# A change to a kernel

A Trainium2 kernel in raw Bass. Each change is traced through the code before it is run; then its result is given, and at the end why.

## The inputs

From the reference program:

~~~python
D_MODEL = 1024
BATCH = 1
SEQ = 512
DEPTH = 1
DEC_BATCH = 1
DEC_SEQ = 64
PAST_LEN = 512
CHUNK = 64
N_META = 16
HEAD_DIM = 64
A_HEADS = 4
B_HEADS = 8
A_WIDTH = A_HEADS * 2 * HEAD_DIM
B_WIDTH = B_HEADS * HEAD_DIM
MIX_WIDTH = A_WIDTH + B_WIDTH
QKV_WIDTH = 3 * MIX_WIDTH
ROT_DIM = HEAD_DIM // 4
ROPE_THETA = 500000.0
Q_BLOCK = 128
N_KEYS = 128
N_EXPERTS = N_KEYS * N_KEYS
PEER_HEADS = 8
PEER_TOPK = 16
D_KEY = 256
TOKEN_BLOCK = 256
EPS = 1e-6
NEG_BIG = -1e30
kernel_name = 'hybrid_diffattn_stickbreak_peer_stream'
_drawn_inputs = setup_inputs
def setup_inputs(seed: int = 0) -> dict:
    key = jax.random.key(seed)
    ks = jax.random.split(key, 19)
    nrm = lambda k, shape, scale=1.0: jax.random.normal(k, shape, jnp.float32) * scale
    t_cache = N_META + PAST_LEN
    return {
        'x_prompt': nrm(ks[0], (BATCH, SEQ, D_MODEL)),
        'x_sample': nrm(ks[1], (DEC_BATCH, DEC_SEQ, D_MODEL)),
        'cache_a_k': nrm(ks[2], (DEPTH, DEC_BATCH, t_cache, A_HEADS, 2 * HEAD_DIM)),
        'cache_a_v': nrm(ks[3], (DEPTH, DEC_BATCH, t_cache, A_HEADS, 2 * HEAD_DIM)),
        'cache_b_k': nrm(ks[4], (DEPTH, DEC_BATCH, t_cache, B_HEADS, HEAD_DIM)),
        'cache_b_v': nrm(ks[5], (DEPTH, DEC_BATCH, t_cache, B_HEADS, HEAD_DIM)),
        'meta_tokens': nrm(ks[6], (N_META, D_MODEL)),
        'g_attn': 1.0 + nrm(ks[7], (DEPTH, D_MODEL), 0.02),
        'w_qkv': nrm(ks[8], (DEPTH, D_MODEL, QKV_WIDTH), D_MODEL ** -0.5),
        'diff_lambda': nrm(ks[9], (DEPTH, 4, HEAD_DIM), 0.1),
        'a_norm_g': 1.0 + nrm(ks[10], (DEPTH, 2 * HEAD_DIM), 0.02),
        'b_norm_g': 1.0 + nrm(ks[11], (DEPTH, HEAD_DIM), 0.02),
        'w_o': nrm(ks[12], (DEPTH, MIX_WIDTH, D_MODEL), MIX_WIDTH ** -0.5),
        'g_ffn': 1.0 + nrm(ks[13], (DEPTH, D_MODEL), 0.02),
        'w_peer_q': nrm(ks[14], (DEPTH, D_MODEL, PEER_HEADS * D_KEY), D_MODEL ** -0.5),
        'peer_sub_keys': nrm(ks[15], (DEPTH, 2, N_KEYS, D_KEY // 2), (D_KEY // 2) ** -0.5),
        'peer_u': nrm(ks[16], (DEPTH, N_EXPERTS, D_MODEL), D_MODEL ** -0.5),
        'peer_v': nrm(ks[17], (DEPTH, N_EXPERTS, D_MODEL), PEER_HEADS ** -0.5),
        'g_final': 1.0 + nrm(ks[18], (D_MODEL,), 0.02),
    }
def setup_inputs(seed=0):
    import zlib
    import numpy as np
    out = dict(_drawn_inputs(seed))
    spreads = {}
    factors = {'diff_lambda': 3.393,
     'a_norm_g': 3.286,
     'b_norm_g': 3.03,
     'g_ffn': 8.462,
     'g_final': 8.307}
    for name, (base, spread) in spreads.items():
        noise = np.random.default_rng([zlib.crc32(name.encode()), seed]).standard_normal(out[name].shape)
        drawn = base * np.exp(spread * noise) if base else spread * noise
        out[name] = __import__('jax').numpy.asarray(drawn.astype(out[name].dtype))
    for name, factor in factors.items():
        out[name] = (out[name] * factor).astype(out[name].dtype)
    return out
~~~

## The kernel

This version passes the check below. Parts that the changes do not touch are left out, as marked.

~~~python
from contextlib import ExitStack
import numpy as np
import concourse.bass as bass
from concourse import mybir
F32 = mybir.dt.float32
F32R = mybir.dt.float32r
U32 = mybir.dt.uint32
ALU = mybir.AluOpType
ACT = mybir.ActivationFunctionType
AX_X = mybir.AxisListType.X
P = 128
D = 1024
KC = D // P
N_META, SEQ, DEC, PAST = 16, 512, 64, 512
HD = 64
AH, BH = 4, 8
KP = N_META + SEQ
T = KP + DEC
TQ = SEQ + DEC
HQ = TQ // 2
HT = T // 2
CHUNK = 64
# ... lines 23 to 25 left out
NEG = -1e30
LOWEST = -3.0e38
N_QKV, N_WO, N_PQ = 24, 8, 16
B_WO = N_QKV
# ... lines 30 to 32 left out
QKV_TILES = list(range(12)) + list(range(20, 24)) + list(range(16, 20)) + list(range(12, 16))
ROPE_LAG = 2
VT_GROUPS = [(kt, 0) for kt in range(6)] + [(kt, 1) for kt in range(6)]
# ... lines 36 to 38 left out
ND = 384
# ... lines 40 to 57 left out
N_GB = ND // GB_TOK
# ... lines 59 to 69 left out
    return next(i for i in range(N_EXP) if along(STEP_LINE, i + 1) > n)
# ... lines 71 to 88 left out
C_ID, C_TRI, C_ONE, C_SEL, C_ROT, C_MASK, C_NEG, C_IOTA = (P * n for n in range(8))
C_IOTA16 = 8 * P
# ... lines 91 to 97 stand in the diff
K_ROWS = [128, 128, 128, 128, 80]
Q_FROM = [0, 112, 240, 368, 496]
# ... lines 100 to 102 left out
UNITS = [
# ... lines 104 to 106 left out
    (0, [(128, 0, 512)]),
]
# ... lines 109 to 114 stand in the diff
    [("p", 1, 0, 400)],
    [("p", 0, 0, 512)],
]
def bass_hybrid_step(nc, x_t, consts, tables, gains, lam_p, cache_k, cache_v, cache_vt, w_tiles, sub_keys,
# ... lines 119 to 121 left out
    h_dram = nc.dram_tensor("residual", (TQ, D), F32).ap()
    with ExitStack() as ctx:
        base = [16512]
        def at(name, shape, dt, off):
            return nc.alloc_sbuf_tensor_at(name, shape, dt, offset=off)
        def fixed(name, shape, dt=F32):
# ... lines 128 to 132 left out
        def sem(name):
            return ctx.enter_context(nc.semaphore(name))
# ... lines 135 to 137 left out
        gn = fixed("gn", [P, G_W])
# ... lines 139 to 141 left out
        stat = fixed("stat", [P, 16])
# ... lines 143 to 145 left out
        w_hi = fixed("w_hi", [P, 2, KC, P], F32R)
        w_lo = fixed("w_lo", [P, 2, KC, P], F32R)
        m0_off = base[0]
        m0_hi = fixed("m0_hi", [P, KC, T], F32R)
        m0_lo = fixed("m0_lo", [P, KC, T], F32R)
        region = base[0]
        assert region <= 229344 - 121472
        off = region
        qkv = at("qkv", [P, 24, T], F32, off)
        off += 24 * T * 4
        v_nat = at("v_nat", [P, 5, 1024], F32, off)
# ... lines 157 to 160 left out
        rtmp = at("rtmp", [P, T], F32, off)
        vs_t = at("vs_t", [P, 8, 80], F32, off + T * 4)
# ... lines 163 to 168 stand in the diff
        off += 2 * T * 4
        assert off <= 229344
        nsq = at("nsq", [P, 2, T], F32, norm_off)
        nrs = at("nrs", [P, T], F32, norm_off + 2 * T * 4)
        ntmp = at("ntmp", [P, 2, T], F32, norm_off + 4 * T * 4)
        sq_sum = at("sq_sum", [P, T], F32, norm_off + 3 * T * 4)
        n1_off = region + 24 * T * 4
# ... lines 176 to 182 stand in the diff
        log_lo = at("log_lo", [P, 2, B_COLS], F32R, off)
        off += 2 * B_COLS * 4
        t_abs = at("t_abs", [P, 3, 512], F32, off)
        off += 6144
        t_pos = at("t_pos", [P, 2, 512], F32, off)
# ... lines 188 to 196 stand in the diff
        ring = [at(f"ring{k}", [P, D], F32, ring_off[k]) for k in range(RING_V)]
        raw_u = [raw[:, 0], raw[:, 1]] + [at(f"raw{k}", [P, KC, P], F32, region + 8192 + 4096 * (k - 2))[:] for k in (2, 3)]
        mq_hi = at("mq_hi", [P, KC, TQ], F32R, region)
        mq_lo = at("mq_lo", [P, KC, TQ], F32R, region + KC * TQ * 4)
        g_st = at("g_st", [P, 2, P, GB_TOK], F32, region + 16384)
        junk = at("junk", [P, D], F32, region + 32768)
        sc_off = region + 36864
# ... lines 204 to 216 left out
        off = norm_off + 6 * T * 4
# ... lines 218 to 256 left out
        act_in = [at(f"act_in{k}", [P, 4, ND], F32, o)
                  for k, o in enumerate((sc_off + 24576, sc_off + 30720, norm_off + 6 * T * 4 + 4608))]
        acc = at("acc", [P, 2, 2, D], F32, region + 16384)
        h_fin = at("h_fin", [P, 5, D], F32, sc_off)
        sq_out = at("sq_out", [P, D], F32, sc_off + 20480)
        b_half = at("b_half", [P, D], F32, region + 32768)
        ss = at("ss", [P, 16], F32, xh_off + 16384)
        ps = ctx.enter_context(nc.psum_tensor("ps", [P, 8, 512], F32))
        psf = ps[:].rearrange("p b n -> p (b n)")
        ident, tri = cst[:, C_ID:C_ID + P], cst[:, C_TRI:C_TRI + P]
        ones, sel = cst[:, C_ONE:C_ONE + P], cst[:, C_SEL:C_SEL + N_HEADS * KC]
        rot, mask = cst[:, C_ROT:C_ROT + P], cst[:, C_MASK:C_MASK + P]
# ... lines 269 to 276 stand in the diff
        w_split = sem("w_split")
# ... lines 278 to 284 stand in the diff
        rot_done, rope_step, rope_done = sem("rot_done"), sem("rope_step"), sem("rope_done")
        lam_in_s = sem("lam_in_s")
        samples_copied = sem("samples_copied")
# ... lines 288 to 290 left out
        b_cum, b_prob, b_av, b_out = sem("b_cum"), sem("b_prob"), sem("b_av"), sem("b_out")
        a_s, a_max, a_neg, a_prob = sem("a_s"), sem("a_max"), sem("a_neg"), sem("a_prob")
        a_step, a_w, a_t, a_wt, a_o, a_out = (sem("a_step"), sem("a_w"), sem("a_t"), sem("a_wt"), sem("a_o"),
                                              sem("a_out"))
# ... lines 295 to 318 left out
        y_stored = sem("y_stored")
        block = ctx.enter_context(nc.Block())
# ... lines 321 to 326 stand in the diff
        ring_slots, last_use, landings = [], [None] * RING_V, [0] * RING_V
        for op in range(N_OPS):
# ... lines 329 to 339 left out
        def _(sp):
            sp.sem_inc(w_split, 2)
# ... lines 342 to 344 left out
            sp.dma_start(gn[:], gains).then_inc(consts_in, 16)
# ... lines 346 to 447 left out
        def _(pool):
# ... lines 449 to 451 left out
            pool.dma_start(k_cache[:, :, 0:KP], cache_k).then_inc(caches_in, 16)
            pool.dma_start(vs_t[:, :, 0:N_META], cache_vt).then_inc(caches_in, 16)
            pool.dma_start(v_cache[:, 1], cache_v[:, :, 512:1024]).then_inc(caches_in, 16)
            pool.wait_ge(tables_in, 16)
            for c in range(8):
                pool.wait_ge(rot_done, c + 1)
                nc.gpsimd.tensor_tensor(qkv[:, c, :], qkv[:, c, :], tab[:, 0, :], MULT).then_inc(cos_done, 1)
            pool.wait_ge(rope_done, 8)
            nc.gpsimd.tensor_copy(k_cache[:, 0:4, KP:T], qkv[:, 4:8, KP:T]).then_inc(samples_copied, 1)
            pool.dma_start(kv_out[0], qkv[:, 4:8, :]).then_inc(ak_stored, 16)
            pool.wait_ge(free_qkv, 4 + 2 * 12)
            nc.gpsimd.tensor_copy(vs_t[:, 0:4, N_META:80], qkv[:, 8:12, KP:T]).then_inc(samples_copied, 1)
            pool.wait_ge(free_qkv, 4 + 2 * 16)
            nc.gpsimd.tensor_copy(vs_t[:, 4:8, N_META:80], qkv[:, 20:24, KP:T]).then_inc(samples_copied, 1)
            pool.wait_ge(free_qkv, 4 + 2 * 20)
            nc.gpsimd.tensor_copy(k_cache[:, 4:8, KP:T], qkv[:, 16:20, KP:T]).then_inc(samples_copied, 1)
            pool.wait_ge(free_qkv, 4 + 2 * N_QKV)
            pool.wait_ge(vt_done, 12)
            pool.dma_start(v_cache[:, 0], cache_v[:, :, 0:512]).then_inc(va_cache_in, 16)
            pool.wait_ge(kv_stored, 48)
            pool.wait_ge(ak_stored, 16)
            pool.wait_ge(a_out, 5 * AH)
            pool.dma_start(subk[:], sub_keys).then_inc(subk_in, 16)
            pool.wait_ge(norm_sems["n2"]["lo"], KC)
            pool.dma_start(g_bc[:], g_rows[0, :].partition_broadcast(P)).then_inc(bc_in, 16)
            for s, (table, blk, k) in enumerate(OPS):
# ... lines 478 to 481 left out
                slot, _, before = ring_slots[s]
                if before is not None:
                    pool.wait_ge(gath_used, before + 1)
                if before is None and slot >= RING_U:
# ... lines 486 to 490 left out
        def _(pe):
            pe.sem_inc(half_done, 4)
            def tile(n, slot, k, free, hi, lo, col, width, after=None, chunk=None, beside=None):
                pe.wait_ge(w_split, n + 3)
                for h in range(2):
                    pe.wait_ge(free, k * 2 + h + 1)
                    c0 = col + h * width
                    m = 0
                    for kc in range(KC):
                        if chunk is not None and h == 0:
                            chunk(kc)
                        for w, x in ((w_hi, hi), (w_hi, lo), (w_lo, hi)):
                            mm = nc.tensor.matmul(ps[:, 2 * slot + h, 0:width], w[:, slot, kc, :],
                                                  x[:, kc, c0:c0 + width], start=(m == 0), stop=(m == 23))
                            m += 1
                            if m == 24:
                                mm.then_inc(half_done, 1)
                            if after is not None:
# ... lines 509 to 523 stand in the diff
                    o = 512 * bank + P * b
                    mm = nc.tensor.matmul(psf[:, o:o + m], factor(b, m), ident[0:m, 0:m], start=True, stop=True)
                mm.then_inc(factored[name], 1)
            def split_of(name):
                return lambda kc: pe.wait_ge(norm_sems[name]["lo"], kc + 1)
            def stat(name, squares, w):
                pe.wait_ge(norm_sems[name]["added"], KC - 1)
                for b in range(5):
                    m = min(P, w - P * b)
                    mm = nc.tensor.matmul(ps[0:m, 4, b:b + 1], squares[:, P * b:P * b + m], ones[:, 0:1],
# ... lines 534 to 542 left out
            def turn_values(i):
                kt, s = VT_GROUPS[i]
# ... lines 545 to 565 left out
                    pe.wait_ge(norm_sems["n1"]["rs"], 2)
                    spread("n1", 6, T, 1, lambda b, m: nrs1[0:m, b:b + 1].broadcast_to((m, P)))
                tile(n, n % 2, n, free_qkv, m0_hi, m0_lo, 0, HT, chunk=split_of("n1") if n == 0 else None,
                     after=(lambda m: stat("n1", sq_sum1, T).then_inc(norm_sems["n1"]["sum"], 1) if m == 23 else None)
                     if n == 1 else None, beside=beside_tile(n))
# ... lines 571 to 580 left out
            def b_sums(idx):
# ... lines 582 to 596 left out
                else:
                    for _, kt, o, n in GROUPS[u]:
# ... lines 599 to 603 left out
                        nm, m0 = (P - 16, 16) if kt == 0 else (P, 0)
                        mm = add(ident_r[:], negm_r[:, m0:m0 + nm], P, o, nm)
                mm.then_inc(b_cum, 1)
            def b_values(idx):
                h, u = idx // 4, idx % 4
                r = 64 * (h % 2)
                pe.wait_ge(b_prob, idx + 1)
                if idx == 0:
                    pe.wait_ge(vt_taken, 12)
                if u == 0 and h >= 1:
                    pe.wait_ge(b_out, h)
                vc = 512 + 64 * h
                for kind, kt, o, n in GROUPS[u]:
                    rows = K_ROWS[kt]
                    if kind == "s":
                        v = v_cache[:, 1, kt, 64 * h:64 * h + 64] if kt < 4 else vs4[0:80, vc:vc + 64]
                        dst, start = ps[r:r + 64, 7, 0:64], kt == 0
                    else:
                        v = v_nat[0:rows, kt, vc:vc + 64]
                        dst, start = ps[r:r + 64, 6, Q_FROM[kt]:512], kt == 4
# ... lines 624 to 629 stand in the diff
                    if s == 0:
                        pe.wait_ge(caches_in, 48)
                        pe.wait_ge(samples_copied, 4)
# ... lines 633 to 637 left out
                    if s >= 6:
                        pe.wait_ge(b_prob, s - 5)
                    for k, (kind, kt, o, n) in enumerate(GROUPS[s % 4]):
                        mm = qk(s // 4, kind, kt, ps[0:K_ROWS[kt], s % 6, o:o + n], k == 0)
# ... lines 642 to 668 stand in the diff
                pe.wait_ge(a_w, idx + 1)
                if idx >= 1:
                    pe.wait_ge(a_wt, idx)
                for kt in range(full):
                    nc.tensor.transpose(ps[:, 4, kt * rows:(kt + 1) * rows], w_a[0:rows, idx % 2, kt * P:(kt + 1) * P],
                                        ident[0:rows, 0:rows])
                nc.tensor.transpose(ps[0:part, 5, 0:rows], w_a[0:rows, idx % 2, full * P:full * P + part],
                                    ident[0:rows, 0:rows]).then_inc(a_t, 1)
            def a_values(idx):
# ... lines 678 to 683 stand in the diff
                    r = P if kt < full else part
                    if i < 4:
# ... lines 686 to 695 stand in the diff
                if idx >= 1:
# ... lines 697 to 723 stand in the diff
                    pe.wait_ge(sc_taken, hp - 1)
                for t in range(4):
# ... lines 726 to 728 left out
                nc.tensor.matmul(ps[r:r + 64, 6, P * (hp % 2):P * (hp % 2) + P], q_t[:, hp % 2, 4 * P:TQ],
                                 subk[:, hp % 2, :], start=True, stop=True).then_inc(sc_done, 1)
            pe.wait_ge(subk_in, 16)
            for u in range(N_PQ):
                slot = u % 2
                pe.wait_ge(w_split, B_PQ + u + 3)
                for h in range(2):
                    pe.wait_ge(free_pq, 2 * u + h + 1)
                    for kc in range(KC):
                        if u == 0 and h == 0:
                            pe.wait_ge(mq_lo_done, kc + 1)
                        for j, (w, x) in enumerate(((w_hi, mq_hi), (w_hi, mq_lo), (w_lo, mq_hi))):
                            mm = nc.tensor.matmul(ps[:, 2 * slot + h, 0:HQ], w[:, slot, kc, :],
# ... lines 742 to 747 left out
                                         skip_group_check=True).then_inc(norm_sems["n2"]["sum"], 1)
# ... lines 749 to 757 left out
            pe.wait_ge(norm_sems["n2"]["lo"], KC)
# ... lines 759 to 809 left out
            for i in range(N_EXP):
                if i in SPLIT:
# ... lines 812 to 814 left out
                    for t in range(3):
                        for n, (p, v) in enumerate(((p_hi, v_hi), (p_hi, v_lo), (p_lo, v_hi))):
                            for h in range(2):
                                mm = nc.tensor.matmul(ps[:, 2 + 2 * t + h, :], p[:, q % 3, t * P:(t + 1) * P],
                                                      v[q % 2][:, 512 * h:512 * h + 512],
                                                      start=(i == 0 and n == 0), stop=False)
                    mm.then_inc(v_done, 1)
# ... lines 822 to 824 left out
                for t in range(3):
                    for h in range(2):
                        mm = nc.tensor.matmul(ps[:, 2 + 2 * t + h, :], act_in[i // 4 % 3][:, i % 4, t * P:(t + 1) * P],
                                              v_buf[i % V_SLOTS][:, 512 * h:512 * h + 512],
                                              start=False, stop=(i == N_EXP - 1))
                mm.then_inc(v_done, 1)
        @block.scalar
        def _(act):
            def hi_part(n, slot, k):
# ... lines 834 to 852 stand in the diff
            for c in range(KC):
                act.wait_ge(x_in[c], 16)
                nc.scalar.mul(m0_hi[:, c, :], xh[:, c, :], gn[:, G_ATTN + c:G_ATTN + c + 1]).then_inc(n1["hi"], 1)
                if c == 1:
                    hi_part(0, 0, 1)
            for c in range(KC):
                if c >= 2:
                    act.wait_ge(n1["added"], c - 1)
                nc.scalar.square(nsq1[:, c % 2, :], xh[:, c, :]).then_inc(n1["sq"], 1)
                if c == 3:
                    hi_part(1, 1, 1)
            act.wait_ge(n1["sum"], 1)
            for m, o, n in ((P, 0, 4), (T - 4 * P, 4, 1)):
                nc.scalar.activation(nrs1[0:m, o:o + n], ps[0:m, 4, o:o + n], ACT.Sqrt, bias=eps[0:m],
                                     scale=1.0 / D).then_inc(n1["std"], 1)
# ... lines 868 to 891 left out
            for s in range(4 * BH + B_LAG + 3):
# ... lines 893 to 899 left out
                if 0 <= done < 4 * BH:
# ... lines 901 to 906 left out
                    e.then_inc(b_prob, 1)
                if s < 4 * BH:
# ... lines 909 to 914 left out
                    for rows, o, n in UNITS[s % 4][1]:
                        t = t_abs[0:rows, s % 3, o:o + n]
                        e = nc.scalar.activation(t, t, ACT.Ln, bias=1.0)
                    e.then_inc(b_ln, 1)
                if 1 <= s <= 4 * BH:
# ... lines 920 to 922 left out
                        act.wait_ge(b_cum, 4 * (h - 1))
                    for rows, o, n in UNITS[u][1]:
# ... lines 925 to 930 stand in the diff
                    rows, w = (P, 144 + P * i) if i < 4 else (64, T)
                    for m in range(2):
# ... lines 933 to 939 stand in the diff
                    h, i = (s - 2) // 5, (s - 2) % 5
                    rows = A_SHAPE[i][0]
                    q0 = N_META + P * i if i < 4 else KP
                    act.wait_ge(a_o, s - 1)
                    nc.scalar.copy(qkv[:, 8 + h, q0:q0 + rows], ps[:, 6 + s % 2, 0:rows]).then_inc(a_out, 1)
                if 1 <= s <= NA:
                    rows, full, part = A_SHAPE[(s - 1) % 5]
# ... lines 947 to 967 stand in the diff
                if c >= 2:
                    act.wait_ge(norm_sems["n2"]["added"], c - 1)
                nc.scalar.square(nsq[:, c % 2, 0:TQ], x).then_inc(norm_sems["n2"]["sq"], 1)
            for u in range(N_WO):
                hi_part(B_WO + u + 1, (u + 1) % 2, (B_WO + u + 1) // 2 + 1)
                if u >= 1:
                    act.wait_ge(free_wo, 4 + 2 * u)
                    residual_highs(u - 1)
            act.wait_ge(free_wo, 4 + 2 * N_WO)
# ... lines 977 to 993 left out
                        act.wait_ge(norm_sems["n2"]["sum"], 1)
                        nc.scalar.activation(nrs[:, 0:5], ps[:, 4, 0:5], ACT.Sqrt, bias=eps,
                                             scale=1.0 / D).then_inc(norm_sems["n2"]["std"], 1)
# ... lines 997 to 999 left out
                        act.wait_ge(norm_sems["n2"]["x"], c + 1)
                        nc.scalar.copy(md_hi[:, c], ntmp[:, c % 2, 0:ND]).then_inc(norm_sems["n2"]["hi"], 1)
# ... lines 1002 to 1089 left out
            for n, (b, m) in enumerate(FIN):
# ... lines 1091 to 1094 left out
                nc.scalar.activation(ss[0:m, 8 + n:9 + n], ss[0:m, n:n + 1], ACT.Sqrt, bias=eps[0:m],
                                     scale=1.0 / D).then_inc(y_std, 1)
        @block.vector
        def _(dve):
            TT, TS = nc.vector.tensor_tensor, nc.vector.tensor_scalar
# ... lines 1100 to 1125 stand in the diff
                if c >= 2:
                    dve.wait_ge(n["added"], c - 1)
                TT(total[:, 0:w], squares[:, 0, 0:w] if c == 1 else total[:, 0:w], squares[:, c % 2, 0:w],
                   ADD).then_inc(n["added"], 1)
            def lambdas():
                dve.wait_ge(lam_in_s, 16)
                lp = lam_in[:].rearrange("p (a b d) -> p a b d", a=2, b=2)
                TT(lp[:, :, 0, :], lp[:, :, 0, :], lp[:, :, 1, :], MULT).then_inc(lam_step, 1)
                dve.wait_ge(lam_step, 1)
                nc.vector.tensor_reduce(lam[:, 0:2], lp[:, :, 0, :], AX_X, ADD).then_inc(lam_step, 1)
                dve.wait_ge(lam_exp, 1)
                TT(lam[:, 4:5], lam[:, 3:4], lam[:, 2:3], SUB).then_inc(lam_step, 1)
                dve.wait_ge(lam_step, 3)
                TS(lam[:, 5:6], lam[:, 4:5], -LAM_INIT, None, ADD).then_inc(lam_step, 1)
                TS(gn[:, G_A:G_A + 1], gn[:, G_A:G_A + 1], 1.0 - LAM_INIT, None, MULT).then_inc(lam_step, 1)
                dve.wait_ge(lam_step, 5)
            dve.wait_ge(consts_in, 32)
            n1 = norm_sems["n1"]
# ... lines 1144 to 1203 left out
            def b_second(idx):
# ... lines 1205 to 1213 left out
                for rows, o, n, m0 in masks:
                    t = t_abs[0:rows, idx % 3, o:o + n]
                    last = TT(t, t, mask[0:rows, m0:m0 + n], MULT)
                last.then_inc(b_log, 1)
            def b_third(idx):
                h, u = idx // 4, idx % 4
                dve.wait_ge(b_hi, idx + 1)
                for rows, o, n in UNITS[u][1]:
                    part = slice(UNITS[u][0] + o, UNITS[u][0] + o + n)
                    last = TT(log_lo[0:rows, h % 2, part], t_abs[0:rows, idx % 3, o:o + n],
                              log_hi[0:rows, h % 2, part].bitcast(F32), SUB)
                last.then_inc(b_lo, 1)
            b_first(0)
            for idx in range(4 * BH):
                if idx + 1 < 4 * BH:
                    b_first(idx + 1)
                if idx >= 1:
                    b_third(idx - 1)
# ... lines 1232 to 1238 stand in the diff
                k_step += 1
                dve.wait_ge(a_step, k_step)
            def a_greatest(idx):
                i = idx % 5
                rows, w = (P, 144 + P * i) if i < 4 else (64, T)
# ... lines 1244 to 1261 stand in the diff
                dve.wait_ge(a_prob, 2 * idx + 2)
                a_step_done(nc.vector.reciprocal(stat[0:rows, 6:8], stat[0:rows, 4:6]))
                TT(stat[0:rows, 8:9], stat[0:rows, 7:8], lam[0:rows, 5:6], MULT).then_inc(a_step, 1)
                k_step += 1
                if idx >= 2:
                    dve.wait_ge(a_t, idx - 1)
                a_step_done(TS(w_a[0:rows, idx % 2, 0:w], p_a[0:rows, p0, 0:w], stat[0:rows, 6:7], None, MULT))
                nc.vector.scalar_tensor_tensor(w_a[0:rows, idx % 2, 0:w], p_a[0:rows, p0 + 1, 0:w], stat[0:rows, 8:9],
# ... lines 1270 to 1283 stand in the diff
                                               mq_hi[:, c].bitcast(F32), MULT, SUB).then_inc(mq_lo_done, 1)
            for u in range(N_WO):
                lo_part(B_WO + u + 1, (u + 1) % 2)
                for h in range(2):
                    dve.wait_ge(half_done, 2 * (B_WO + u) + h + 5)
                    dst = xh[:, u, N_META + h * HQ:N_META + (h + 1) * HQ]
                    TT(dst, ps[:, 2 * (u % 2) + h, 0:HQ], dst, ADD).then_inc(free_wo, 1)
# ... lines 1291 to 1302 left out
            def select(places):
                for s, hp in places:
                    last = nc.vector.max(s16[:, hp_rows(s) + hp, 0:8], score[s][:, hp, :])
# ... lines 1306 to 1318 left out
            n2 = norm_sems["n2"]
# ... lines 1320 to 1344 left out
            def top(s):
                H = RT_HEADS[s]
# ... lines 1347 to 1627 left out
        args.append(nc.dram_tensor(name, a.shape, F32, kind="ExternalInput").ap())
# ... lines 1629 to 1639 left out
~~~

## The check

Each version is built for the chip and then run in the instruction-level simulator with its race detector on. The run must end, and the outputs must be finite and agree with the reference within bounds. A version can fail by a data race, a semaphore race, a deadlock, NaN or inf, wrong values, a read of memory that it has not written, or a refusal by the build. The simulator fills memory that was never written with NaN and refuses most reads of bytes that still belong to an earlier tile.

## Change 1, to the kernel above

~~~diff
--- before.py
+++ after.py
@@ -91,7 +91,6 @@
 C_EPS = C_IOTA16 + TOPK
 C_W = C_EPS + 1
 N_HEADS = AH + BH
-NM_BANK = (4, 6, 2)
 G_ATTN, G_FFN, G_FINAL, G_A, G_B = 0, 8, 16, 24, 25
 G_W = 26
 PK = [0, 1, 2, 3, 4]
@@ -109,6 +108,8 @@
 B_LAG = 4
 NA = 5 * AH
 A_SHAPE = [(P, i + 1, 16) for i in range(4)] + [(64, 4, 80)]
+NM_JOBS = [(4, 0), (5, 1), (6, 5), (7, 6), (0, 10), (1, 15), (2, 16), (3, NA)]
+NM_ORDER = [c for c, _ in NM_JOBS]
 GROUPS = [
     [("s", kt, S_OFF[kt] - 1328, 64) for kt in range(4)] + [("p", 4, 256, 16), ("s", 4, 272, 64)],
     [("p", 3, 272, 144), ("p", 2, 0, 272)],
@@ -163,6 +164,9 @@
         factor1 = at("factor1", [P, T], F32, off + T * 4 + 2560)
         norm_off = off
         off += 4 * 4096
+        msq = at("msq", [P, T], F32, off + 16 * T)
+        mfac = at("mfac", [P, T], F32, off + 20 * T)
+        mtmp = at("mtmp", [P, 2, T], F32, off + 24 * T)
         k_cache = at("k_cache", [P, 8, T], F32, off)
         off += 8 * T * 4
         tab = at("tab", [P, 2, T], F32, off)
@@ -176,7 +180,6 @@
         nsq1 = at("nsq1", [P, 2, T], F32, n1_off)
         sq_sum1 = at("sq_sum1", [P, T], F32, n1_off + 2 * T * 4)
         nrs1 = at("nrs1", [P, 8], F32, n1_off + 3 * T * 4)
-        head_f = at("head_f", [P, 5, BH * HD], F32, region)
         off = m0_off
         log_hi = at("log_hi", [P, 2, B_COLS], F32R, off)
         off += 2 * B_COLS * 4
@@ -188,9 +191,9 @@
         off += 4096
         assert off <= region
         prob = at("prob", [P, 3, 512], F32, region + 8 * T * 4)
-        p_a = at("p_a", [P, 4, T], F32, m0_off)
-        w_a = at("w_a", [P, 2, T], F32, m0_off + 16 * T)
-        wt_a = at("wt_a", [P, 2, 5, P], F32, m0_off + 24 * T)
+        p_a = at("p_a", [P, 4, T], F32, region + 48 * T)
+        w_a = at("w_a", [P, 2, T], F32, region + 64 * T)
+        wt_a = [v_nat[:, :, 512 + P * k:512 + P * (k + 1)] for k in range(2)]
         md_hi = at("md_hi", [P, KC, ND], F32R, m0_off)
         md_lo = at("md_lo", [P, KC, ND], F32R, m0_off + KC * ND * 4)
         ring_off = [m0_off + 2 * KC * ND * 4 + 4096 * k for k in range(3)] + [region + 4096 * k for k in range(4)]
@@ -269,8 +272,7 @@
         negm, iota = cst[:, C_NEG:C_NEG + P], cst[:, C_IOTA:C_IOTA + P]
         iota16, eps = cst[:, C_IOTA16:C_IOTA16 + TOPK], cst[:, C_EPS:C_EPS + 1]
         consts_in, x_in = sem("consts_in"), [sem(f"x_in{c}") for c in range(KC)]
-        head_f_ready = sem("head_f_ready")
-        factored = {n: sem(f"{n}_factored") for n in ("n1", "nm", "n2")}
+        factored = {n: sem(f"{n}_factored") for n in ("n1", "n2")}
         tables_in, caches_in, va_cache_in = sem("tables_in"), sem("caches_in"), sem("va_cache_in")
         raw_in = [sem(f"raw_in{k}") for k in range(RAW_SLOTS)]
         hi_ready = sem("hi_ready")
@@ -278,7 +280,9 @@
         half_done = sem("half_done")
         free_qkv, free_wo, free_pq = sem("free_qkv"), sem("free_wo"), sem("free_pq")
         norm_sems = {n: {k: sem(f"{n}_{k}") for k in ("sq", "added", "sum", "std", "rs", "x", "hi", "lo") if k != no}
-                     for n, no in (("n1", "x"), ("nm", "added"), ("n2", "rs"))}
+                     for n, no in (("n1", "x"), ("n2", "rs"))}
+        nm_sq, nm_sum, nm_ln, nm_fac = sem("nm_sq"), sem("nm_sum"), sem("nm_ln"), sem("nm_fac")
+        nm_x, nm_hi, nm_lo = sem("nm_x"), sem("nm_hi"), sem("nm_lo")
         factor1_ready = sem("factor1_ready")
         vt_done, vt_taken = sem("vt_done"), sem("vt_taken")
         cos_done = sem("cos_done")
@@ -321,6 +325,10 @@
         MULT, ADD, SUB = ALU.mult, ALU.add, ALU.subtract
         def merged(c):
             return qkv[:, 8 + c if c < 4 else 16 + c, N_META:T]
+        def nm_job(step):
+            return next((j for j, (_, at_step) in enumerate(NM_JOBS) if at_step == step), None)
+        def a_bank(m):
+            return 2 - 2 * m
         def groups_of(i, lag):
             g0 = G_PER * (i - G_AT - lag)
             return [g for g in range(g0, g0 + G_PER) if 0 <= g < N_GRP]
@@ -509,15 +517,6 @@
                                 after(24 * h + m - 1)
                     if beside is not None:
                         beside(h)
-            def norm_sum(name, c, w, weights=ones[:, 0:1]):
-                pe.wait_ge(norm_sems[name]["sq"], c + 1)
-                r = weights.shape[1]
-                for b in range(5):
-                    m = min(P, w - P * b)
-                    sq = nsq[:, c % 2, P * b:P * b + m]
-                    mm = nc.tensor.matmul(ps[0:m, 4, r * b:r * b + r], sq, weights,
-                                          start=(c == 0 and b == 0), stop=(c == KC - 1), skip_group_check=True)
-                mm.then_inc(norm_sems[name]["sum"], 1)
             def spread(name, bank, w, r, factor):
                 for b in range(5):
                     m = min(P, w - P * b)
@@ -624,6 +623,27 @@
                     mm = nc.tensor.matmul(dst, v, prob[0:rows, idx % 3, o:o + n], start=start, stop=True,
                                           skip_group_check=True)
                 mm.then_inc(b_av, 1)
+            def a_scores(idx, maps=(0, 1)):
+                h, i = idx // 5, idx % 5
+                if i == 3:
+                    pe.wait_ge(nm_ln, 2 * sum(at_step < idx for _, at_step in NM_JOBS))
+                for m in maps:
+                    if idx == 0:
+                        pe.wait_ge(b_prob, 4 * BH - 5 if m == 0 else 4 * BH - 1)
+                    else:
+                        pe.wait_ge(a_prob, 2 * idx - 1 + m)
+                    r = slice(64 * m, 64 * m + 64)
+                    if i < 4:
+                        q = qkv[r, h, N_META + P * i:N_META + P * (i + 1)]
+                        w, keys, rows = 144 + P * i, qkv[r, 4 + h, :], P
+                    else:
+                        pe.wait_ge(samples_copied, 1)
+                        q, w, keys, rows = qkv[r, h, KP:T], T, k_cache[r, h, :], 64
+                    for b0 in range(0, w, 512):
+                        n = min(512, w - b0)
+                        mm = nc.tensor.matmul(ps[0:rows, a_bank(m) + b0 // 512, 0:n], q, keys[:, b0:b0 + n],
+                                              start=True, stop=True)
+                    mm.then_inc(a_s, 1)
             pe.wait_ge(b_consts, 1)
             for s in range(4 * BH + B_LAG + 2):
                 if s < 4 * BH:
@@ -642,27 +662,10 @@
                     mm.then_inc(b_z, 1)
                 if 0 <= s - B_LAG < 4 * BH:
                     b_sums(s - B_LAG)
+                if s == 4 * BH + B_LAG:
+                    a_scores(0, (0,))
                 if s > B_LAG + 1:
                     b_values(s - B_LAG - 2)
-            pe.wait_ge(b_out, BH)
-            pe.wait_ge(samples_copied, 1)
-            pe.wait_ge(va_cache_in, 16)
-            def a_scores(idx):
-                h, i = idx // 5, idx % 5
-                for m in range(2):
-                    if idx >= 1:
-                        pe.wait_ge(a_prob, 2 * idx - 1 + m)
-                    r = slice(64 * m, 64 * m + 64)
-                    if i < 4:
-                        q = qkv[r, h, N_META + P * i:N_META + P * (i + 1)]
-                        w, keys, rows = 144 + P * i, qkv[r, 4 + h, :], P
-                    else:
-                        q, w, keys, rows = qkv[r, h, KP:T], T, k_cache[r, h, :], 64
-                    for b0 in range(0, w, 512):
-                        n = min(512, w - b0)
-                        mm = nc.tensor.matmul(ps[0:rows, 2 * m + b0 // 512, 0:n], q, keys[:, b0:b0 + n],
-                                              start=True, stop=True)
-                    mm.then_inc(a_s, 1)
             def a_transpose(idx):
                 i = idx % 5
                 rows, full, part = A_SHAPE[i]
@@ -678,6 +681,10 @@
                 h, i = idx // 5, idx % 5
                 rows, full, part = A_SHAPE[i]
                 pe.wait_ge(a_wt, idx + 1)
+                if idx == 0:
+                    pe.wait_ge(b_out, BH)
+                if i == 4:
+                    pe.wait_ge(va_cache_in, 16)
                 if idx >= 2:
                     pe.wait_ge(a_out, idx - 1)
                 for kt in range(full + 1):
@@ -686,10 +693,26 @@
                         v = v_nat[0:r, kt, h * P:(h + 1) * P]
                     else:
                         v = v_cache[:, 0, kt, h * P:(h + 1) * P] if kt < 4 else vs4[0:80, h * P:(h + 1) * P]
-                    wt = wt_a[0:r, idx % 2, kt, 0:rows]
+                    wt = wt_a[idx % 2][0:r, kt, 0:rows]
                     mm = nc.tensor.matmul(ps[:, 6 + idx % 2, 0:rows], v, wt, start=(kt == 0), stop=(kt == full))
                 mm.then_inc(a_o, 1)
-            a_scores(0)
+            def nm_means(j):
+                c, step = NM_JOBS[j]
+                pe.wait_ge(nm_sq, j + 1)
+                main, tail = (1, 3) if step < NA else (4, 5)
+                if step < NA and j >= 1:
+                    pe.wait_ge(nm_ln, 2 * j)
+                if step == NA:
+                    pe.wait_ge(a_wt, NA)
+                for b, o, n in ((main, 0, 512), (tail, 512, TQ - 512)):
+                    if c < AH:
+                        mm = nc.tensor.matmul(ps[:, b, 0:n], ones, msq[:, o:o + n], start=True, stop=True)
+                    else:
+                        for r in (0, HD):
+                            mm = nc.tensor.matmul(ps[r:r + HD, b, 0:n], ones[r:r + HD, 0:HD], msq[r:r + HD, o:o + n],
+                                                  start=True, stop=True)
+                mm.then_inc(nm_sum, 1)
+            a_scores(0, (1,))
             for idx in range(NA + 1):
                 if idx + 1 < NA:
                     a_scores(idx + 1)
@@ -697,27 +720,23 @@
                     a_values(idx - 1)
                 if idx < NA:
                     a_transpose(idx)
-            for c in range(KC):
-                norm_sum("nm", c, TQ, sel[:, N_HEADS * c:N_HEADS * (c + 1)])
-            pe.wait_ge(norm_sems["nm"]["rs"], 2)
-            def nm_factors(c):
-                if c >= 3:
-                    pe.wait_ge(norm_sems["nm"]["x"], c - 2)
-                if c == 4:
-                    pe.wait_ge(head_f_ready, 1)
-                def factor(b, m):
-                    if c < 4:
-                        return nrs[0:m, N_HEADS * b + c:N_HEADS * b + c + 1].broadcast_to((m, P))
-                    return head_f[0:m, b, P * (c - 4):P * (c - 3)]
-                spread("nm", NM_BANK[c % 3], TQ, N_HEADS, factor)
-            def merged_chunk(kc):
-                if kc < KC - 3:
-                    nm_factors(kc + 3)
-                pe.wait_ge(norm_sems["nm"]["lo"], kc + 1)
-            for c in range(3):
-                nm_factors(c)
-            for u in range(N_WO):
-                tile(B_WO + u, u % 2, u, free_wo, m0_hi, m0_lo, 0, HQ, chunk=merged_chunk if u == 0 else None)
+                if nm_job(idx) is not None:
+                    nm_means(nm_job(idx))
+            pe.wait_ge(w_split, B_WO + 3)
+            pe.wait_ge(a_prob, 2 * NA)
+            for last in (False, True):
+                for h in range(2):
+                    pe.wait_ge(free_wo, h + 1)
+                    for j in range(KC - 1, KC) if last else range(KC - 1):
+                        pe.wait_ge(nm_lo, j + 1)
+                        kc, cols = NM_ORDER[j], slice(h * HQ, (h + 1) * HQ)
+                        for n, (w, x) in enumerate(((w_hi, m0_hi), (w_hi, m0_lo), (w_lo, m0_hi))):
+                            mm = nc.tensor.matmul(ps[:, h, 0:HQ], w[:, 0, kc, :], x[:, kc, cols],
+                                                  start=(j == 0 and n == 0), stop=(last and n == 2))
+                    if last:
+                        mm.then_inc(half_done, 1)
+            for u in range(1, N_WO):
+                tile(B_WO + u, u % 2, u, free_wo, m0_hi, m0_lo, 0, HQ)
             def head_scores(hp):
                 pe.wait_ge(free_pq, 6 + 2 * hp)
                 if hp >= 2:
@@ -834,19 +853,6 @@
                 act.wait_ge(raw_in[slot], k * 16)
                 act.wait_ge(half_done, n * 2 + 2)
                 nc.scalar.copy(w_hi[:, slot], raw[:, slot]).then_inc(hi_ready, 1)
-            def squares(name, c, src, w):
-                if c >= 2:
-                    act.wait_ge(norm_sems[name]["sum"], c - 1)
-                nc.scalar.square(nsq[:, c % 2, 0:w], src).then_inc(norm_sems[name]["sq"], 1)
-            def deviations(name, w, scale, r=1):
-                act.wait_ge(norm_sems[name]["sum"], KC)
-                for m, o, n in ((P, 0, 4 * r), (w - 4 * P, 4 * r, r)):
-                    nc.scalar.activation(nrs[0:m, o:o + n], ps[0:m, 4, o:o + n], ACT.Sqrt, bias=eps[0:m],
-                                         scale=scale).then_inc(norm_sems[name]["std"], 1)
-            def highs(name, w):
-                for c in range(KC):
-                    act.wait_ge(norm_sems[name]["x"], c + 1)
-                    nc.scalar.copy(m0_hi[:, c, 0:w], ntmp[:, c % 2, 0:w]).then_inc(norm_sems[name]["hi"], 1)
             nc.scalar.preload_act_table_set("sqrt_and_others")
             act.wait_ge(consts_in, 32)
             n1 = norm_sems["n1"]
@@ -925,6 +931,27 @@
                         off = UNITS[u][0] + o
                         e = nc.scalar.copy(log_hi[0:rows, h % 2, off:off + n], t_abs[0:rows, (s - 1) % 3, o:o + n])
                     e.then_inc(b_hi, 1)
+            def nm_square(j):
+                act.wait_ge(b_out, BH)
+                if NM_JOBS[j][0] < AH:
+                    act.wait_ge(a_out, 5 * NM_JOBS[j][0] + 5)
+                if j >= 1:
+                    act.wait_ge(nm_sum, j)
+                nc.scalar.square(msq[:, 0:TQ], merged(NM_JOBS[j][0])).then_inc(nm_sq, 1)
+            def nm_factor(j):
+                c, step = NM_JOBS[j]
+                act.wait_ge(nm_sum, j + 1)
+                if j >= 1:
+                    act.wait_ge(nm_x, j)
+                main, tail = (1, 3) if step < NA else (4, 5)
+                for b, o, n in ((main, 0, 512), (tail, 512, TQ - 512)):
+                    nc.scalar.activation(mfac[:, o:o + n], ps[:, b, 0:n], ACT.Ln, bias=eps,
+                                         scale=1.0 / (P if c < AH else HD)).then_inc(nm_ln, 1)
+                act.wait_ge(nm_ln, 2 * j + 2)
+                nc.scalar.activation(mfac[:, 0:TQ], mfac[:, 0:TQ], ACT.Exp, scale=-0.5).then_inc(nm_fac, 1)
+            def nm_high(j):
+                act.wait_ge(nm_x, j + 1)
+                nc.scalar.copy(m0_hi[:, NM_JOBS[j][0], 0:TQ], mtmp[:, j % 2, 0:TQ]).then_inc(nm_hi, 1)
             for s in range(NA + 2):
                 if s < NA:
                     i = s % 5
@@ -933,7 +960,8 @@
                         act.wait_ge(a_neg, 2 * s + m + 1)
                         if s >= 2:
                             act.wait_ge(a_w, s - 1)
-                        nc.scalar.activation(p_a[0:rows, 2 * (s % 2) + m, 0:w], psf[0:rows, 1024 * m:1024 * m + w],
+                        o = 512 * a_bank(m)
+                        nc.scalar.activation(p_a[0:rows, 2 * (s % 2) + m, 0:w], psf[0:rows, o:o + w],
                                              ACT.Exp, bias=stat[0:rows, 2 + m:3 + m], scale=SCALE,
                                              accum_out=stat[0:rows, 4 + m:5 + m]).then_inc(a_prob, 1)
                 if s >= 2:
@@ -947,21 +975,20 @@
                     act.wait_ge(a_t, s)
                     if s >= 3:
                         act.wait_ge(a_o, s - 2)
-                    nc.scalar.copy(wt_a[:, (s - 1) % 2, 0:full, 0:rows],
+                    nc.scalar.copy(wt_a[(s - 1) % 2][:, 0:full, 0:rows],
                                    ps[:, 4, 0:full * rows].rearrange("p (k q) -> p k q", q=rows))
-                    nc.scalar.copy(wt_a[0:part, (s - 1) % 2, full, 0:rows], ps[0:part, 5, 0:rows]).then_inc(a_wt, 1)
+                    nc.scalar.copy(wt_a[(s - 1) % 2][0:part, full, 0:rows], ps[0:part, 5, 0:rows]).then_inc(a_wt, 1)
+                if nm_job(s - 1) is not None:
+                    nm_factor(nm_job(s - 1))
+                if s < NA and nm_job(s) is not None:
+                    nm_square(nm_job(s))
+                if nm_job(s - 2) is not None:
+                    nm_high(nm_job(s - 2))
             act.wait_ge(a_out, 5 * AH)
-            for c in range(KC):
-                squares("nm", c, merged(c), TQ)
-            deviations("nm", TQ, 1.0, N_HEADS)
-            act.wait_ge(norm_sems["nm"]["rs"], 2)
+            nm_square(KC - 1)
+            nm_factor(KC - 1)
+            nm_high(KC - 1)
             act.wait_ge(ak_stored, 16)
-            by_head = nrs[:, 0:5 * N_HEADS].rearrange("p (b h) -> p b h", b=5)[:, :, AH:N_HEADS]
-            wide = head_f[:].rearrange("p b (h d) -> p b h d", h=BH)
-            nc.scalar.copy(wide[:, 0:4], by_head[:, 0:4].unsqueeze(3).broadcast_to((P, 4, BH, HD)))
-            m = TQ - 4 * P
-            nc.scalar.copy(wide[0:m, 4], by_head[0:m, 4].unsqueeze(2).broadcast_to((m, BH, HD))).then_inc(head_f_ready, 1)
-            highs("nm", TQ)
             def residual_highs(c):
                 x = xh[:, c, N_META:T]
                 nc.scalar.mul(mq_hi[:, c], x, gn[:, G_FFN + c:G_FFN + c + 1]).then_inc(mq_hi_done, 1)
@@ -1100,26 +1127,6 @@
             def lo_part(n, slot, src=None):
                 dve.wait_ge(hi_ready, n + 1)
                 TT(w_lo[:, slot], raw[:, slot] if src is None else src, w_hi[:, slot].bitcast(F32), SUB).then_inc(w_split, 1)
-            def factors(name, w, r=1):
-                dve.wait_ge(norm_sems[name]["std"], 2)
-                for m, o, n in ((P, 0, 4 * r), (w - 4 * P, 4 * r, r)):
-                    nc.vector.reciprocal(nrs[0:m, o:o + n], nrs[0:m, o:o + n]).then_inc(norm_sems[name]["rs"], 1)
-            def spread_factors(name, w):
-                dve.wait_ge(factored[name], 1)
-                return psf[:, 512 * 6:512 * 6 + w]
-            def normed(name, src, gain, w, factor=None):
-                s = norm_sems[name]
-                def low(c):
-                    dve.wait_ge(s["hi"], c + 1)
-                    TT(m0_lo[:, c, 0:w], ntmp[:, c % 2, 0:w], m0_hi[:, c, 0:w].bitcast(F32), SUB).then_inc(s["lo"], 1)
-                for c in range(KC):
-                    if c >= 2:
-                        dve.wait_ge(s["lo"], c - 1)
-                    f = spread_factors(name, w) if factor is None else factor(c)
-                    nc.vector.scalar_tensor_tensor(ntmp[:, c % 2, 0:w], src(c), gain(c), f, MULT, MULT).then_inc(s["x"], 1)
-                    if c >= 1:
-                        low(c - 1)
-                low(KC - 1)
             def add_squares(name, c, squares, total, w):
                 n = norm_sems[name]
                 dve.wait_ge(n["sq"], c + 1)
@@ -1232,7 +1239,6 @@
                 b_second(idx)
             b_third(4 * BH - 1)
             k_step = 0
-            dve.wait_ge(b_out, BH)
             def a_step_done(ins):
                 nonlocal k_step
                 ins.then_inc(a_step, 1)
@@ -1244,18 +1250,35 @@
                 for m in range(2):
                     dve.wait_ge(a_s, 2 * idx + m + 1)
                     if i < 4:
-                        e0 = 1024 * m + w
+                        e0 = 512 * a_bank(m) + w
                         if w > 512 and w - CHUNK < 512:
-                            nc.vector.memset(psf[0:CHUNK, e0 - CHUNK:1024 * m + 512], NEG)
-                            a_step_done(nc.vector.memset(psf[0:CHUNK, 1024 * m + 512:e0], NEG))
+                            nc.vector.memset(psf[0:CHUNK, e0 - CHUNK:e0 - w + 512], NEG)
+                            a_step_done(nc.vector.memset(psf[0:CHUNK, e0 - w + 512:e0], NEG))
                         else:
                             a_step_done(nc.vector.memset(psf[0:CHUNK, e0 - CHUNK:e0], NEG))
-                    nc.vector.tensor_reduce(stat[0:rows, m:m + 1], psf[0:rows, 1024 * m:1024 * m + w], AX_X,
+                    o = 512 * a_bank(m)
+                    nc.vector.tensor_reduce(stat[0:rows, m:m + 1], psf[0:rows, o:o + w], AX_X,
                                             ALU.max).then_inc(a_max, 1)
                     dve.wait_ge(a_max, 2 * idx + m + 1)
                     TS(stat[0:rows, 2 + m:3 + m], stat[0:rows, m:m + 1], -SCALE, None, MULT).then_inc(a_neg, 1)
+            def nm_scaled(j):
+                c = NM_JOBS[j][0]
+                dve.wait_ge(nm_fac, j + 1)
+                if j >= 2:
+                    dve.wait_ge(nm_lo, j - 1)
+                nc.vector.scalar_tensor_tensor(mtmp[:, j % 2, 0:TQ], merged(c),
+                                               gn[:, G_A:G_A + 1] if c < AH else gn[:, G_B:G_B + 1], mfac[:, 0:TQ],
+                                               MULT, MULT).then_inc(nm_x, 1)
+            def nm_low(j):
+                c = NM_JOBS[j][0]
+                dve.wait_ge(nm_hi, j + 1)
+                TT(m0_lo[:, c, 0:TQ], mtmp[:, j % 2, 0:TQ], m0_hi[:, c, 0:TQ].bitcast(F32), SUB).then_inc(nm_lo, 1)
             a_greatest(0)
             for idx in range(NA):
+                if nm_job(idx - 3) is not None:
+                    nm_low(nm_job(idx - 3))
+                if nm_job(idx - 2) is not None:
+                    nm_scaled(nm_job(idx - 2))
                 i = idx % 5
                 rows, w = (P, 144 + P * i) if i < 4 else (64, T)
                 p0 = 2 * (idx % 2)
@@ -1270,14 +1293,8 @@
                                                w_a[0:rows, idx % 2, 0:w], MULT, ADD).then_inc(a_w, 1)
                 if idx + 1 < NA:
                     a_greatest(idx + 1)
-            dve.wait_ge(a_t, 5 * AH)
-            dve.wait_ge(a_o, 5 * AH)
-            factors("nm", TQ, N_HEADS)
-            def head_factors(c):
-                dve.wait_ge(factored["nm"], c + 1)
-                return psf[:, 512 * NM_BANK[c % 3]:512 * NM_BANK[c % 3] + TQ]
-            normed("nm", lambda c: merged(c), lambda c: gn[:, G_A:G_A + 1] if c < 4 else gn[:, G_B:G_B + 1], TQ,
-                   head_factors)
+            nm_scaled(KC - 1)
+            nm_low(KC - 1)
             def route_low(c):
                 dve.wait_ge(mq_hi_done, c + 1)
                 nc.vector.scalar_tensor_tensor(mq_lo[:, c], xh[:, c, N_META:T], gn[:, G_FFN + c:G_FFN + c + 1],
~~~

### Trace

1. Hunks in order.
 - `NM_BANK` goes; `NM_JOBS` (chunk, step) and `NM_ORDER` arrive. With `AH = 4`, `NA = 20`, so the last job is (3, 20).
 - `msq`, `mfac`, `mtmp` are laid on `k_cache` bytes 16T to 32T, which are `k_cache[:, 4:8]`, the B keys.
 - `head_f` goes. `p_a` moves to region + 48T (`qkv[:, 12:16]`), `w_a` to region + 64T (`qkv[:, 16:18]`), `wt_a` into `v_nat` columns 512 to 767.
 - Semaphores `nm_sq`, `nm_sum`, `nm_ln`, `nm_fac`, `nm_x`, `nm_hi`, `nm_lo` replace the "nm" set.
 - Helpers `nm_job` and `a_bank` (map 0 in bank 2, map 1 in bank 0).
 - PE: `norm_sum` goes; `a_scores` moves earlier and splits; `nm_means` is added; the first w_o tile is written by hand.
 - ACT: old norm helpers go; `nm_square`, `nm_factor`, `nm_high` enter the A loop.
 - DVE: old helpers go, and so does the `b_out` wait; `nm_scaled` and `nm_low` are added.

2. Memory moves. `p_a` covers B queries and `w_a` covers B keys. ACT's first `p_a` write waits `a_neg`, which follows `a_s`, and `a_scores(0, (0,))` is issued at s = 36, after every `qk` (s up to 31). The Trainium skill on TensorE says that matmuls complete in program order, so the last `qk` has read its operands. Whether the `kv_out` stores of `qkv[16:20]` are finished by then depends on waits in lines that are left out; no guess is made. `wt_a` columns serve B heads 0 to 3, and all of `b_values` precedes `a_transpose(0)`, whose `a_t` ACT waits for. `msq` is written after `act.wait_ge(b_out, BH)`, so B's `k_cache` heads are finished; A reads only `k_cache[r, h]` with h below 4. Closed on the printed lines.

3. Do the first A scores hit a live B bank? B unit s uses bank s % 6. Bank 2 was last used by s = 26, needing `b_prob` 27, and the wait is `4 * BH - 5` = 27. Bank 0 was last used by s = 30, needing 31, and the wait is `4 * BH - 1` = 31. Banks 4 and 5 (s = 28, 29) are covered by that 31. Bank 1 (s = 31) needs 32, which `b_values(31)` waits for before `nm_means(0)`. Banks 6 and 7 are covered by `pe.wait_ge(b_out, BH)` in `a_values(0)`.

4. Banks 1 and 3 are shared by the nm means and the score tails of i = 3 and 4. `a_scores` with i == 3 waits `nm_ln` at idx 3, 8, 13, 18 for 4, 8, 10, 14, which is two per job of a smaller step. Conversely `nm_means` at step 5 comes after `a_scores(5)`, which waited `a_prob` 10, so idx 4's tails are read. Step 20 uses banks 4 and 5 behind `a_wt` 20. The bank sharing holds.

5. First nm trips, looking for a cycle. ACT s = 0: `nm_square(0)`, `nm_sq` = 1. PE idx 0: `nm_means(0)`, `nm_sum` = 1. ACT s = 1: `nm_factor(0)`, `nm_ln` = 2, `nm_fac` = 1, then `nm_square(1)`. PE idx 1: `nm_means(1)` has `nm_sq` 2 and `nm_ln` 2. DVE idx 2: `nm_scaled(0)`, `nm_x` = 1. ACT s = 2: `nm_factor(1)` meets `nm_sum` 2 and `nm_x` 1, reaching `nm_ln` = 4, which frees `a_scores(3)` at PE idx 2; `nm_high(0)` follows. DVE idx 3: `nm_low(0)`, `nm_scaled(1)`. No cycle in these trips.

6. A middle trip, step 10, job 4, chunk 0. `nm_square(4)` at ACT s = 10 waits `a_out` 5, and idx 4's copy was issued at s = 6. Step 16, chunk 2: `a_out` 15 needs idx 14, copied at s = 16 ahead of the square in that same body. Both are met.

7. The last trips of the ACT loop, `for s in range(NA + 2)`, so s = 0 to 21. The square has a guard: `if s < NA and nm_job(s) is not None`. At s = 20, `nm_job(20)` is 7, but 20 < 20 is false, so `nm_square(7)` is left to the tail `nm_square(KC - 1)`. Does the factor have the same guard? It reads `if nm_job(s - 1) is not None: nm_factor(nm_job(s - 1))`, with none, and stands in the loop body at the indent of the other `if` lines. At s = 21, s - 1 = 20 and `nm_job(20)` returns 7. Thus `nm_factor(7)` is issued inside the loop, ahead of the tail's square.

8. Following it. `nm_factor(7)` begins `act.wait_ge(nm_sum, j + 1)`, that is 8. `nm_sum` is incremented once per `nm_means`, and jobs 0 to 6 have given 7. The eighth comes from `nm_means(7)` at PE idx 20, which begins `pe.wait_ge(nm_sq, j + 1)`, again 8. `nm_sq` rises only in `nm_square`: seven calls at steps 0, 1, 5, 6, 10, 15, 16, and the eighth stands behind the blocked wait on the same ACT stream. ACT waits for PE and PE waits for ACT. No other printed line adds to either semaphore. The Trainium skill's overview gives each engine one instruction stream with its own program counter, so ACT cannot run past the wait.

9. Could the other offsets also misfire? `nm_high` at s - 2 reaches at most 19, which is no job. DVE's `nm_job(idx - 2)` and `nm_job(idx - 3)` stop at 17 and 16, so job 7 is left to the DVE tail. Only the factor call is one step too long.

10. The hand-written w_o tile: `half_done` rises twice, as `tile` would do, and j = 7 (chunk 3) closes both accumulations in banks 0 and 1, while the first seven chunks come from `NM_ORDER`. With the wait `a_prob` 40 those banks are free. PE never reaches it, being held in `nm_means(7)`. The new matmuls of c >= 4 put row group r into output partitions r, which are separate quadrants of one bank.

11. Weighing: the cross-wait of step 8 does not depend on timing and occurs on every schedule at the end of the A phase. Nothing printed fails certainly before it; the `kv_out` store order is unseen and only possible. The forecast is that ACT and PE stop on `nm_sum` 8 and `nm_sq` 8, with Pool and DVE stalled behind them.

Verdict before the run: it deadlocks (chance of passing: 3 in 100).

### Result

The version deadlocked.

~~~text
DeadlockException: Deadlock detected!
simulate(): machine quiescent with 5 timeline(s) still parked — deadlock:
  Core 0: ACT waits for PE, PE waits for ACT.
  Core 0: ACT is stuck at I-13538 (EventSemaphore, just before kernel.py:948): nm_sum (Sem139) is 7 and must be >= 8. PE I-5178 (Matmult, kernel.py:709) would add 1, but comes 2 instructions after I-5176, where PE is stuck.
  Core 0: PE is stuck at I-5176 (EventSemaphore, just before kernel.py:709): nm_sq (Sem138) is 7 and must be >= 8. ACT I-13547 (Activation, kernel.py:940) would add 1, but comes 6 instructions after I-13538, where ACT is stuck.
  Core 0: SP is stuck at I-227 (DMACopy, kernel.py:357): w_split (Sem119) is 27 and must be >= 28. DVE I-17041 (TensorTensor, kernel.py:1129) would add 1, but comes 3 instructions after I-17036, where DVE is stuck; 150 more instructions would add to it.
  Core 0: PL is stuck at I-1287 (DMACopy, kernel.py:484): n2_lo (Sem137) is 0 and must be >= 8. DVE I-17157 (TensorTensor, kernel.py:1339) would add 1, but comes 70 instructions after I-17036, where DVE is stuck; 7 more instructions would add to it.
  Core 0: DVE is stuck at I-17036 (EventSemaphore, just before kernel.py:1269): nm_fac (Sem141) is 7 and must be >= 8. ACT I-13542 (Activation, kernel.py:951) would add 1, but comes 3 instructions after I-13538, where ACT is stuck; 1 more instruction would add to it.
~~~

## Trying a fix

Steps 7 and 8 found this: at `s = 21` the unguarded `nm_factor(nm_job(s - 1))` makes ACT want `nm_sum` 8 with 7 given, while PE wants `nm_sq` 8, also at 7. The factor call needs the bound that leaves job 7 to the tail, which already runs `nm_square`, `nm_factor` and `nm_high` in order.

~~~diff
--- before.py
+++ after.py
@@ -979,5 +979,5 @@
                                    ps[:, 4, 0:full * rows].rearrange("p (k q) -> p k q", q=rows))
                     nc.scalar.copy(wt_a[(s - 1) % 2][0:part, full, 0:rows], ps[0:part, 5, 0:rows]).then_inc(a_wt, 1)
-                if nm_job(s - 1) is not None:
+                if s <= NA and nm_job(s - 1) is not None:
                     nm_factor(nm_job(s - 1))
                 if s < NA and nm_job(s) is not None:
~~~

Jobs 0 to 6 keep their calls, the last at `s = 17`. The tail then squares job 7, `nm_means(7)` gives `nm_sum` 8, and one factor call brings `nm_ln` to 16 and `nm_fac` to 8; DVE's tail answers with `nm_x` 8 and `nm_lo` 8. The remaining risk is a hidden race: `w_a` lies on B keys whose store order rests on left-out lines, or later code reuses memory without the removed DVE waits. Passing is likely. Chance of passing: 86 in 100.

The patched version failed with a data race.

~~~text
RaceCondition: Single-core race (core 0)
WRITE(msq_72) without proper synchronization with prior op WRITE(subk_123) that updates subk_in to 16, but this WRITE only waited on subk_in >= 0. The prior op is SDMA packets on SWDGE queue 0 (qPoolDynamic) engines 0,1,2,3,4,5,6,7,8,9,10,11,12,13,14,15 (#7 on engine 0).
Prior Instruction I-1285 :  PL DMACopy wait:S[a_out]>=20 out=[dt.float32@subk_123_set:[[256, 128], [1, 256]]] in=[dt.float32@sub_keys_set:[[256, 128], [1, 256]]] queue=qPoolDynamic mode=Copy oob_is_err=True cce_op=AluOpType.bypass single_packet=False ant_dge_precooked=False  update:S[subk_in]+=16
Current Instruction I-13541 : ACT Activation wait:S[nm_sum]>=7 out=[dt.float32@msq_72_set:[[592, 128], [1, 576]]] in=[dt.float32@qkv_65_set+6528:[[14208, 128], [1, 576]], 0, 1, 0] func=ActivationFunctionType.Square  update:S[nm_sq]++1
~~~

### A second try, on top of the first

The first fault is gone: `nm_sum` is at 7 as `nm_square(7)` needs, and the race it hid now shows. The current instruction is ACT's square into `msq`; the prior one is Pool's DMA into `subk`, which shares bytes with it and starts once `a_out` is 20. That wait was enough while `k_cache` was last read by A units. The change laid `msq`, `mfac` and `mtmp` on `k_cache` and left job 7 after `a_wait` of the same count: `act.wait_ge(a_out, 5 * AH)` stands before `nm_square(KC - 1)`. So both start at `a_out` 20, unordered. The DMA belongs after the norms. `nm_lo` 8 is the last link of `nm_sq`, `nm_sum`, `nm_fac`, `nm_x`, `nm_hi`, so one Pool wait covers every use of all three tiles, wherever `subk` lies; a wait in ACT on `subk_in` would let the norm destroy the loaded keys.

~~~diff
--- before.py
+++ after.py
@@ -480,4 +480,5 @@
             pool.wait_ge(ak_stored, 16)
             pool.wait_ge(a_out, 5 * AH)
+            pool.wait_ge(nm_lo, KC)
             pool.dma_start(subk[:], sub_keys).then_inc(subk_in, 16)
             pool.wait_ge(norm_sems["n2"]["lo"], KC)
~~~

DVE raises `nm_lo` eight times, the last in `nm_low(KC - 1)`, and nothing before it needs `subk_in`: PE waits for `subk_in` 16 only after the w_o tiles, so no cycle arises. The wait for `a_out` stays. The removed DVE waits on `a_t` and `a_o` are implied by `nm_fac` 8. The remaining risk is another later tile, placed by left-out lines on `mfac`, `mtmp` or moved `w_a` bytes. Passing is more likely than not. Chance of passing: 84 in 100.

The patched version passed the check.

The run confirms both hunks together; no chip ran it. The patch cures both faults: the guard leaves job 7 to the tail, and the `subk` load follows the norms. It gives up the load's overlap with job 7, and the kept `a_out` wait is now redundant. Bytes of its own for `subk` would also remove the race, if the layout has room, which rests on left-out lines. In try 2, "`a_wait` of the same count" names nothing in the kernel; the wait is `act.wait_ge(a_out, 5 * AH)`.

## Why change 1 failed

The deciding rule comes from the code: a wait issued ahead, on one stream, of an instruction without which its count cannot be reached is never met. The Trainium skill's architecture page adds that each engine has its own instruction stream and program counter. Before the change all squares were issued in one ACT loop ahead of `deviations`, so no factor could overtake a square.

The second fault has its own rule: two writers of the same bytes on different engines need a wait, or a chain of waits, that joins the later to the end of the earlier. A count that lets both go does not order one after the other. Before the change, the norm's squares and products lay in `nsq` and `ntmp`, outside `k_cache`, so the load's wait for the A units sufficed.

A chip would hang too on the first fault, since the waits are in the program itself; not run.

The trace in hindsight. The forecast was right about the first failure, and steps 7 and 8 decided it. The step count in step 6 and the `nm_ln` counts in step 4 agree with a recount.

The words "Closed on the printed lines" in step 2 go too far. That step asks only who used the bytes of `msq`, `mfac` and `mtmp` before, not who writes there next. The first try's run showed that next writer: Pool's `subk` load, released by the A units' count ahead of job 7. The place of `subk` is in left-out lines, but its DMA and the wait before it are printed, and were worth asking about. The deadlock had hidden this race.

Step 2 left open whether the stores of `qkv[16:20]` end in time, because those waits are in left-out lines. The patched version keeps the same moves and passed with the race detector on, so no race was found there.

To carry over. When pipelined stages run at different lags inside one loop and the last job is finished by calls after it, run each stage's guard at the final trips. Check that no later stage of that job is issued in the loop before its first stage. When tiles are laid on freed memory, ask also who writes those bytes next, and whether that writer waits for the last job.
